# A change to a kernel

A Trainium2 kernel in raw Bass. Each change is traced through the code before it is run; then its result is given, and at the end why.

## The inputs

From the reference program:

~~~python
D_MODEL = 1024
BATCH = 1
SEQ = 1024
DEPTH = 2
DEC_BATCH = 8
DEC_SEQ = 4
PAST_LEN = 8192
PAGE_SIZE = 128
N_EVEN = (DEPTH + 1) // 2
N_ODD = DEPTH // 2
EPS = 1e-6
A_CH = 256
A_CONV = 31
B_HEAD_DIM = 64
B_HPG = 4
B_WINDOWS = (128, 512, 2048)
B_DILATIONS = (1, 4, 16)
B_GROUPS = 3
B_HEADS = B_GROUPS * B_HPG
B_SUB_WINDOW = 128
B_BLOCK = 128
N_BUCKETS = 32
MAX_DISTANCE = 2048
C_CH = 512
C_CONV = 3
D_CH = 512
D_GROUPS = 4
D_GROUP_CH = D_CH // D_GROUPS
D_CHUNK = 128
FFN_HIDDEN = -(-8 * D_MODEL // (3 * 256)) * 256
E_IN = 2 * A_CH + 3 * B_HEADS * B_HEAD_DIM
E_OUT_IN = A_CH + B_HPG * B_HEAD_DIM
O_IN = 3 * C_CH + 2 * D_CH
O_OUT_IN = C_CH + D_CH
kernel_name = "hybrid_confconv_dilattn_shortconv_gmlp_step"
~~~

The reference program's inputs, by name, type and shape:

~~~text
x_prompt: float32 [1, 1024, 1024]
x_sample: float32 [8, 4, 1024]
c_prompt: float32 [1, 1024]
c_sample: float32 [8, 1024]
state_a_conv: float32 [1, 8, 30, 256]
cache_b_kv0: float32 [1, 8, 128, 2, 4, 64]
cache_b_kv1: float32 [1, 8, 512, 2, 4, 64]
cache_b_kv2: float32 [1, 8, 2048, 2, 4, 64]
state_c_conv: float32 [1, 8, 2, 512]
rel_bias_table: float32 [32, 12]
ada_w: float32 [2, 1024, 6144]
ada_b: float32 [2, 6144]
norm_mix_g: float32 [2, 1024]
norm_ffn_g: float32 [2, 1024]
ffn_w_gate_up: float32 [2, 1024, 5632]
ffn_w_down: float32 [2, 2816, 1024]
final_norm_g: float32 [1024]
e_w_in: float32 [1, 1024, 2816]
a_conv_w: float32 [1, 31, 256]
a_conv_b: float32 [1, 256]
a_ln_g: float32 [1, 256]
a_ln_b: float32 [1, 256]
e_w_out: float32 [1, 512, 1024]
o_w_in: float32 [1, 1024, 2560]
c_conv_w: float32 [1, 3, 512]
c_conv_b: float32 [1, 512]
d_ln_g: float32 [1, 512]
d_ln_b: float32 [1, 512]
d_spatial_w: float32 [1, 4, 128, 128]
d_spatial_b: float32 [1, 4, 128]
o_w_out: float32 [1, 1024, 1024]
~~~

## The kernel

This version passes the check below. Parts that the changes do not touch are left out, as marked.

~~~python
from contextlib import ExitStack
from dataclasses import dataclass
import numpy as np
import concourse.bass as bass
from concourse import mybir
F32 = mybir.dt.float32
F32R = mybir.dt.float32r
ALU = mybir.AluOpType
ACT = mybir.ActivationFunctionType
AX_X = mybir.AxisListType.X
P = 128
D_MODEL = 1024
KT = D_MODEL // P
SEQ = 1024
NB, NS = 8, 4
S_TOK = NB * NS
TOK = SEQ + S_TOK
BLK = TOK // 3
# ... lines 19 to 21 left out
HPG, DH = 4, 64
# ... lines 23 to 27 left out
EPS = 1e-6
# ... lines 29 to 33 left out
V_ADA, V_MIX, V_FFN, V_FIN, V_AW, V_AB, V_ALG, V_ALB, V_CW, V_CB, V_DLG, V_DLB, V_ALL = (
# ... lines 35 to 41 left out
def shape_constants():
    ident = np.eye(P, dtype=np.float32)
# ... lines 44 to 64 left out
    own = (col_b[None] == row_b[:, None]) & (col_s[None] == row_s[:, None])
# ... lines 66 to 74 left out
    return {"other_step": other_step, "select": select, "ident": ident, "rel_prompt": prompt, "rel_sample": onehot, "mask_sample": mask, "row_step": steps,
            "pair_sum": np.tile(np.eye(S_TOK, 9, dtype=np.float32), (4, 1))}
# ... lines 77 to 131 left out
def make_plan():
# ... lines 133 to 148 left out
        items.append(Item(kind, weights=weights, col=col, unit=take("unit"),
                          big=take("big", 2 if kind == "project" else 8), **kw))
    def pieces(weights, col, **kw):
        made = []
# ... lines 153 to 160 left out
    def one(kind, count=0, **kw):
# ... lines 162 to 261 left out
    def down_pieces(weights, col, **kw):
        made = []
# ... lines 264 to 329 left out
def build_trunk(nc: bass.Bass, A: dict, O: dict):
# ... lines 331 to 341 left out
    R_MH, R_ML = region(4 * TILE4), region(4 * TILE4)
    R_W = region((NRAW + 2) * 8192)
    R_V = region(8192)
    R_T = region(KT * TILE4 // 2)
    def at(name, off, shape, dt=F32):
        return nc.alloc_sbuf_tensor_at(name, shape, dt, offset=off)[:]
    small = [top[0]]
    def keep(name, shape, dt=F32):
        size = (int(np.prod(shape[1:])) * 4 + 31) // 32 * 32
        small[0] += size
        return at(name, small[0] - size, shape, dt)
    x = at("x", R_X, [P, KT, TOK])
    h_hi = at("h_hi", R_HH, [P, KT, TOK], F32R)
    h_lo = at("h_lo", R_HL, [P, KT, TOK], F32R)
    mid_hi = at("mid_hi", R_MH, [P, 2, 2, TOK], F32R)
    mid_lo = at("mid_lo", R_ML, [P, 2, 2, TOK], F32R)
    w_raw = [at(f"w_raw{s}", R_W + 8192 * s, [P, 2048]) for s in range(NRAW)]
    w_lo = [at(f"w_lo{s}", R_W + 8192 * s, [P, 2048], F32R) for s in range(NRAW)]
    w_hi = [at(f"w_hi{s}", R_W + 8192 * (NRAW + s), [P, 2048], F32R) for s in range(2)]
    tmp = at("tmp", R_T, [P, 4, TOK])
# ... lines 362 to 369 stand in the diff
    mod = keep("mod", [P, 12, KT, 9])
    acc_s = keep("acc_s", [P, KT, S_TOK])
    new_qk = keep("new_qk", [P, 512])
# ... lines 373 to 410 left out
    bias = at("bias", R_T + 10624, [P, HPG, 256])
# ... lines 412 to 425 left out
    q_own = at("q_own", R_HL + 16896, [P, 4, 769])
    q_rows = at("q_rows", R_HL + 30496, [P, 6, 2, 4, 4])
# ... lines 428 to 433 stand in the diff
    ln_t = at("ln_t", R_ML, [P, 2, TOK])
    ws_raw = at("ws_raw", R_ML + 2 * TILE4, [P, 4, P])
# ... lines 436 to 440 left out
    nt = at("nt", R_MH, [P, KT, TOK])
# ... lines 442 to 446 left out
    d_o = nc.dram_tensor("scratch_o", (3, SEQ, 264), F32, kind="Internal").ap()
    d_kv = nc.dram_tensor("scratch_kv", (3, S_TOK, 512), F32, kind="Internal").ap()
    with ExitStack() as ctx:
# ... lines 450 to 461 left out
        def misc(q):
            return ps[:, misc_banks[misc_place[q][0]], :]
        def left(q):
            return misc_free[misc_place[q][0]]
        def sem(name):
            return ctx.enter_context(nc.semaphore(name))
        in_loaded, x_loaded, tabs_loaded = sem("in_loaded"), sem("x_loaded"), sem("tabs_loaded")
        raw_loaded = [sem(f"raw_loaded{s}") for s in range(NRAW)]
        w_hi_done, w_lo_done = sem("w_hi_done"), sem("w_lo_done")
        big_ready, misc_ready = sem("big_ready"), sem("misc_ready")
        big_free = [sem(f"big_free{s}") for s in range(2)]
        misc_free = [sem(f"misc_free{s}") for s in range(5)]
        dve_link, pool_link = sem("dve_link"), sem("pool_link")
        c_silu, consts_made, tab_made = sem("c_silu"), sem("consts_made"), sem("tab_made")
# ... lines 476 to 483 stand in the diff
        h_pool, h_dve = sem("h_pool"), sem("h_dve")
        ln_rs = sem("ln_rs")
        ln_sum, ln_sq, ln_sqsum, ln_scaled, ln_out = (
            sem("ln_sum"), sem("ln_sq"), sem("ln_sqsum"), sem("ln_scaled"), sem("ln_out"))
        mixed_hi, mixed_ready = sem("mixed_hi"), sem("mixed_ready")
        hid_hi, hid_lo = sem("hid_hi"), sem("hid_lo")
        st_packed, c_packed = sem("st_packed"), sem("c_packed")
        conv_step, st_stored = sem("conv_step"), sem("st_stored")
        bias_loaded, bias_fixed, k_stored, kv_stored = (
            sem("bias_loaded"), sem("bias_fixed"), sem("k_stored"), sem("kv_stored"))
        qk_half, sc_max, exp_done = sem("qk_half"), sem("sc_max"), sem("exp_done")
        o_stored = [sem(f"o_stored{s}") for s in range(4)]
        smp_loaded, sel_loaded, qw_zero, qw_made = sem("smp_loaded"), sem("sel_loaded"), sem("qw_zero"), sem("qw_made")
        cache_loaded = [sem(f"cache_loaded{s}") for s in range(3)]
        new_half, s_qked = sem("new_half"), sem("s_qked")
        s_max, s_exp, s_norm, v_used = sem("s_max"), sem("s_exp"), sem("s_norm"), sem("v_used")
        nat_loaded = [sem(f"nat_loaded{g}") for g in range(3)]
        comb_m, comb_e, comb_done = sem("comb_m"), sem("comb_e"), sem("comb_done")
        c_loaded, cpad_made, cst_stored, cconv_done = sem("c_loaded"), sem("cpad_made"), sem("cst_stored"), sem("cconv_done")
        d_loaded, wsT_made, wsS_loaded, vd_stored, yd_made = (
            sem("d_loaded"), sem("wsT_made"), sem("wsS_loaded"), sem("vd_stored"), sem("yd_made"))
        y_scaled, y_stored, caches_moved = sem("y_scaled"), sem("y_stored"), sem("caches_moved")
        def big_evacuated(e, t):
            e.wait_ge(big_free[t % 2], t // 2 + 1)
        def misc_evacuated(e, q):
            e.wait_ge(left(q), misc_place[q][1] + 1)
# ... lines 510 to 517 left out
        for it in dense_items:
# ... lines 519 to 524 left out
        ORDER = (2, 0, 1)
        TURN_OF_TILE = {n: 0 if n >= 6 else 1 if n < 2 else 2 for n in range(9)}
        OUT_ORDER = (6, 7, 8, 0, 1, 2, 3, 4, 5)
        def cols(turn):
            b = ORDER[turn]
# ... lines 530 to 541 stand in the diff
        x_tiles = [it.x for it in plan if it.kind == "x_in"]
        use_at = {(it.of or it).unit: i for i, it in enumerate(plan) if (it.of or it).unit is not None}
# ... lines 544 to 550 left out
        for i, it in enumerate(plan):
# ... lines 552 to 592 left out
        def _(sp):
# ... lines 594 to 620 left out
            def load_cache(c):
# ... lines 622 to 632 left out
                rows = [A[f"cache_b_kv{g}"][0, b, :, kv].rearrange("w h e -> w (h e)") for g in range(3)]
# ... lines 634 to 637 left out
            def store_tokens(g):
                made = [tokens_misc["tokens_v", g, 6], tokens_misc["tokens_v", g, 7], tokens_misc["tokens_new", g, 0]]
# ... lines 640 to 642 left out
                for kv, src in ((0, k_rows), (1, v_toks[g % 2])):
                    if g == 0:
                        sp.dma_start(dst[:, kv, :], src[:, 0 if kv == 0 else 7, :]).then_inc(k_stored, 16)
                    elif g == 1:
                        rows = src[:, 0:4, :] if kv == 0 else src[:, 1:8:2, :]
# ... lines 648 to 718 left out
        def _(act):
            def split_hi(u):
                r = raw_of[u]
                act.wait_ge(raw_loaded[r.slot], 16 * r.turn)
                if u >= 2:
                    act.wait_ge(*unit_end[u - 2])
                act.activation(w_hi[u % 2], w_raw[r.slot], ACT.Copy).then_inc(w_hi_done, 1)
            def evacuate(t, func, dst, **kw):
                act.wait_ge(big_ready, t + 1)
                return act.activation(blocks(dst), big(t)[:, :, 0:BLK], func, **kw).then_inc(big_free[t % 2], 1)
            def square0(k):
                if k >= 3:
                    act.wait_ge(sq0_summed, k - 2)
                dst = tmp[:, 2, 0:SEQ] if k == 0 else tmp[:, 3, 0:SEQ] if k % 2 else sq_first[:, 0:SEQ]
                act.activation(dst, x[:, k, 0:SEQ], ACT.Square).then_inc(sq0_made, 1)
# ... lines 734 to 742 stand in the diff
                    act.wait_ge(xn_made, 24 * n + 8 * turn + k + 1)
                    if turn == 0 and k == 0:
                        act.wait_ge(scales_made, n + 1)
                    shift, src, dst = mod[:, c, k, 0:1], nt[:, k, cols(turn)], h_hi[:, k, cols(turn)]
                    if k in LO_DVE:
                        act.activation(dst, src, ACT.Identity, bias=shift).then_inc(nhi_act, 1)
                    else:
                        act.activation(src, src, ACT.Identity, bias=shift).then_inc(aff_made, 1)
# ... lines 751 to 760 stand in the diff
            def exponents(g, i):
                step, nk = 16 * g + i, P * key_tiles(g, i // 2)
                act.wait_ge(sc_max, step + 1)
                for h in range(2):
                    o = o_rows[:, step % 4, :]
                    last = act.activation(sc[:, i % 2, h * nk:h * nk + nk], sc[:, i % 2, h * nk:h * nk + nk],
                                          ACT.Exp, bias=o[:, 130 + h:131 + h], accum_out=o[:, 128 + h:129 + h])
                last.then_inc(exp_done, 1)
            def leave(it, m):
# ... lines 770 to 776 left out
                elif it.role == "f_up":
                    big_evacuated(act, t)
                    act.activation(mid_hi[:, it.j % 2, m, :], tmp[:, m, :], ACT.Copy).then_inc(hid_hi, 1)
# ... lines 780 to 807 left out
            for it in plan:
# ... lines 809 to 813 left out
                elif it.kind == "ada":
# ... lines 815 to 819 left out
                    act.activation(ada_rows[rows_at(it.k)], misc(it.misc)[:, 0:256], ACT.Copy)\
                        .then_inc(left(it.misc), 1)
                elif it.kind == "x_in":
                    if it.k % 2:
                        act.wait_ge(big_ready, it.x + 1)
                        act.activation(x[:, it.k, 0:SEQ].rearrange("p (b n) -> p b n", b=2), big(it.x)[:, 0:2, :], ACT.Copy)
                        act.activation(x[:, it.k, SEQ:TOK], big(it.x)[:, 2, 0:S_TOK], ACT.Copy)\
                            .then_inc(big_free[it.x % 2], 1)
# ... lines 828 to 865 stand in the diff
                            act.wait_ge(big_ready, t + 1)
                            act.activation(y_rows[0:rows, m, :].rearrange("p (b n) -> p b n", b=2), big(t)[0:rows, 0:2, :],
                                           ACT.Copy).then_inc(big_free[t % 2], 1)
                elif it.kind == "project":
                    if it.first is None and it.unit + 1 in unit_end:
                        split_hi(it.unit + 1)
# ... lines 872 to 910 left out
                elif it.kind == "attend_store":
# ... lines 912 to 914 left out
                    rows = d_o[g][:, 132 * a:132 * a + 132]
# ... lines 916 to 938 left out
                elif it.kind == "ln_var":
# ... lines 940 to 944 left out
                    for m in range(it.nt):
                        act.wait_ge(ln_scaled, 2 if it.which == "a" else first + m + 1)
                        G, B = (V_ALG, V_ALB) if it.which == "a" else (V_DLG, V_DLB)
                        if it.which == "a":
                            act.activation(s if m == 0 else q, v[:, m, :], ACT.Silu, bias=vecs[:, B + m:B + m + 1],
                                           scale=vecs[:, G + m:G + m + 1]).then_inc(ln_out, 1)
                        else:
                            act.activation(v[:, m, :], v[:, m, :], ACT.Identity, bias=vecs[:, B + m:B + m + 1],
                                           scale=vecs[:, G + m:G + m + 1]).then_inc(ln_out, 1)
# ... lines 954 to 1006 left out
        def _(dve):
            link = [0]
            def own(ins):
                link[0] += 1
                ins.then_inc(dve_link, 1)
                dve.wait_ge(dve_link, link[0])
# ... lines 1013 to 1027 left out
            def residual(it, i):
                t, d = it.of.big + i, it.of
                dve.wait_ge(big_ready, t + 1)
                for bank, turn, m in parts(i):
                    c = cols(turn)
                    ins = dve.scalar_tensor_tensor(x[:, m, c], big(t)[:, bank, 0:c.stop - c.start],
                                                   mod[:, 6 * d.layer + d.gate, m, 0:1], x[:, m, c], ALU.mult, ALU.add)
                    if ORDER[turn] == 2:
                        ins = dve.tensor_tensor(acc_s[:, m, :], big(t)[:, bank, LAST:BLK], acc_s[:, m, :], ALU.add)
                ins.then_inc(big_free[t % 2], 1)
            def gate_sample(it):
                gate = mod[:, 6 * it.of.layer + it.of.gate, :, 1:9].unsqueeze(3).to_broadcast([P, KT, NB, NS])
                big_evacuated(dve, it.of.big + 2)
# ... lines 1041 to 1067 stand in the diff
                    .then_inc(affs_made, 1)
            def sample_low(it):
                dve.wait_ge(xs_hi, it.n + 1)
                dve.tensor_tensor(h_lo[:, :, SEQ:TOK], nt[:, :, SEQ:TOK], h_hi[:, :, SEQ:TOK].bitcast(F32), ALU.subtract)\
                    .then_inc(xs_lo, 1)
            def lows(it, turn, ks):
                c = cols(turn)
                for k in ks:
                    hi_made(dve, it.n, turn, k)
                    dve.scalar_tensor_tensor(h_lo[:, k, c], nt[:, k, c], mod[:, 6 * it.layer + 3 * it.which, k, 0:1],
                                             h_hi[:, k, c].bitcast(F32), ALU.add, ALU.subtract).then_inc(h_dve, 1)
            def scaled_and_low(it, turn):
                for k in range(0, KT, 2):
                    scaled(it, turn, (k, k + 1))
                    if k:
                        lows(it, turn, (k - 2,))
                lows(it, turn, (KT - 2,))
# ... lines 1085 to 1096 left out
            def leave(it, m):
# ... lines 1098 to 1142 left out
                if it.role == "f_up":
                    for m in range(2):
                        dve.wait_ge(hid_hi, hidden_done(it, m))
                        low(mid_lo[:, it.j % 2, m, :], mid_hi[:, it.j % 2, m, :], tmp[:, m, :]).then_inc(hid_lo, 1)
                if it.role == "c_out":
                    for m in range(2):
                        dve.wait_ge(mixed_hi, 4 + 2 * it.j + m + 1)
                        ins = low(mid_lo[:, it.j, m, :], mid_hi[:, it.j, m, :], tmp[:, m, :])
                    ins.then_inc(mixed_ready, 1)
            for it in plan:
                if it.kind == "setup":
# ... lines 1154 to 1159 stand in the diff
                    dve.tensor_copy(vecs[:, 0:V_ALL], misc(it.vec)[:, 0:V_ALL]).then_inc(left(it.vec), 1)
                    dve.wait_ge(misc_ready, it.c + 1)
                    c_tile = misc(it.c)[:, 0:9 * KT].rearrange("p (k c) -> p k c", k=KT)
                    dve.tensor_copy(cs[:, :, 0:9], c_tile).then_inc(left(it.c), 1)
                    dve.wait_ge(tabs_loaded, 16 * 6)
                    dve.wait_ge(misc_ready, it.ext + 1)
                    own(dve.tensor_copy(st_fm, misc(it.ext)[:, 0:2 * NB * EXT_A]))
                    dve.tensor_copy(tab_s, tab.rearrange("k (g h) -> k g h", g=3).unsqueeze(3)
                                    .to_broadcast([N_BUCKETS, 3, HPG, S_TOK])).then_inc(left(it.ext), 1)
                    dve.tensor_copy(tab_b[0:N_BUCKETS], tab.unsqueeze(2).to_broadcast([N_BUCKETS, 12, P])).then_inc(tab_made, 1)
                elif it.kind == "x_in":
                    if it.k % 2 == 0:
                        dve.wait_ge(big_ready, it.x + 1)
                        dve.tensor_copy(x[:, it.k, 0:SEQ].rearrange("p (b n) -> p b n", b=2), big(it.x)[:, 0:2, :])
                        dve.tensor_copy(x[:, it.k, SEQ:TOK], big(it.x)[:, 2, 0:S_TOK]).then_inc(big_free[it.x % 2], 1)
                    if it.k:
                        add_square(it.k - 1)
                elif it.kind == "rel":
# ... lines 1178 to 1181 left out
                    for n in range(2):
# ... lines 1183 to 1191 left out
                        dve.engine_nop().then_inc(left(q), 1)
                elif it.kind == "ada_out":
# ... lines 1194 to 1196 left out
                    dve.tensor_tensor(mod[:, 6 * layer + cb // 4, 2 * (cb % 4):2 * (cb % 4) + 2, :],
                                      misc(it.misc)[:, 0:18].rearrange("p (m c) -> p m c", m=2),
                                      vecs[:, col:col + 2].unsqueeze(2).to_broadcast([P, 2, 9]), ALU.add)\
                        .then_inc(left(it.misc), 1)
                elif it.kind == "norm":
# ... lines 1202 to 1231 stand in the diff
                            scaled(it, 0, (0, 1))
# ... lines 1233 to 1255 stand in the diff
                        dve.wait_ge(big_ready, t + 1)
                        dve.tensor_copy(y_rows[0:rows, m, :].rearrange("p (b n) -> p b n", b=2), big(t)[0:rows, 0:2, :])\
                            .then_inc(big_free[t % 2], 1)
                    for i in range(8):
# ... lines 1260 to 1266 stand in the diff
                        elif i == 5:
# ... lines 1268 to 1275 stand in the diff
                    root(it, 2)
                    finals(2, range(KT))
                    for i in range(2, 9, 2):
                        rows_out(i)
                elif it.kind == "project":
                    for m in range(2):
                        leave(it, m)
                elif it.kind == "part":
                    if it.k == KT - 1:
                        leave(it.of, it.m)
                elif it.kind == "a_state":
                    for m in range(2):
                        big_evacuated(dve, by_role["a_lin", 0].big + m)
                    dve.tensor_copy(st_fm.rearrange("p (m b t) -> p m b t", m=2, b=NB), ext_s[:, :, :, NS:NS + EXT_A])\
                        .then_inc(st_packed, 1)
                elif it.kind == "conv":
# ... lines 1292 to 1295 left out
                    for sample in range(2):
# ... lines 1297 to 1302 left out
                        else:
                            dve.wait_ge(conv_step, 4 * (k - 1) + 2 * m + sample + 1)
                            ins = dve.scalar_tensor_tensor(dst, src, w, dst, ALU.mult, ALU.add)
                        ins.then_inc(conv_step, 1)
                elif it.kind == "c_conv":
# ... lines 1308 to 1315 left out
                    for k in range(C_CONV):
                        for m in range(2):
                            w = vecs[:, V_CW + 4 * k + 2 * it.j + m:V_CW + 4 * k + 2 * it.j + m + 1]
                            for sample in range(2):
# ... lines 1320 to 1326 left out
                                else:
                                    dve.wait_ge(cconv_done, before - 4 + 2 * m + sample + 1)
                                    ins = dve.scalar_tensor_tensor(dst, src, w, dst, ALU.mult, ALU.add)
# ... lines 1330 to 1342 left out
                elif it.kind == "attend_qk":
# ... lines 1344 to 1354 left out
                    ins = dve.tensor_tensor(s, misc(q)[:, 0:2 * nk].rearrange("p (h k) -> p h k", h=2),
# ... lines 1356 to 1366 left out
                elif it.kind == "ln_sum":
# ... lines 1368 to 1375 left out
                    for m in range(1, it.nt):
                        ins = dve.tensor_tensor(s, v[:, 0, :] if m == 1 else s, v[:, m, :], ALU.add)
# ... lines 1378 to 1380 left out
                elif it.kind == "ln_mean":
# ... lines 1382 to 1384 left out
                    for m in range(it.nt):
                        ins = dve.scalar_tensor_tensor(blocks(v[:, m, :]), big(it.big)[:, :, 0:BLK], -float(D_MODEL // C),
# ... lines 1387 to 1426 left out
                elif it.kind == "s_soft":
# ... lines 1428 to 1436 left out
                    ins = dve.tensor_tensor(p_s[:, 0:P], T[:, 0, 0:P], bias_s[:, 0, 0:P], ALU.add)
                    for g in (1, 2):
                        for st in range(NS):
                            at_ = P * (4 * g - 3 + st)
                            ins = dve.scalar_tensor_tensor(p_s[:, at_:at_ + P], T[:, g, P * st:P * st + P],
# ... lines 1442 to 1457 left out
                elif it.kind == "comb":
                    rows = nat.rearrange("p g n a c -> p g (n a) c")
# ... lines 1460 to 1464 left out
                    for g in range(3):
                        ins = dve.tensor_tensor(C[:, 1 + g], C[:, 0], rows[:, g, :, 130:132], ALU.subtract)
                    ins.then_inc(comb_m, 1)
                    dve.wait_ge(comb_e, 1)
                    for g in range(3):
                        ins = dve.tensor_tensor(C[:, 4 + g], C[:, 1 + g], rows[:, g, :, 128:130], ALU.mult)
# ... lines 1471 to 1474 left out
                    for g in range(3):
                        ins = dve.tensor_tensor(C[:, 1 + g], C[:, 1 + g], C[:, 7], ALU.mult)
                    own(ins)
                    O_ = [rows[:, g, :, 0:128].rearrange("p n (h d) -> p n h d", h=2) for g in range(3)]
                    for g in range(3):
                        ins = dve.tensor_tensor(O_[g], O_[g], C[:, 1 + g].unsqueeze(3).to_broadcast([P, 16, 2, DH]), ALU.mult)
# ... lines 1481 to 1483 left out
                elif it.kind == "s_out":
                    dve.wait_ge(misc_ready, it.misc + 1)
                    acc = misc(it.misc)[:, 0:128].rearrange("p (a h t) -> p a h t", a=2, h=2)
# ... lines 1487 to 1555 left out
        def _(pool):
            link = [0]
            def own(ins):
                link[0] += 1
                ins.then_inc(pool_link, 1)
                pool.wait_ge(pool_link, link[0])
# ... lines 1562 to 1569 left out
            def move_caches(b):
                for g in range(3):
                    W = WINDOWS[g]
                    src = A[f"cache_b_kv{g}"][0, b, NS:W].rearrange("w k h e -> (w k h e)")
# ... lines 1574 to 1587 stand in the diff
                    hi_made(pool, it.n, turn, k)
                    pool.tensor_tensor(h_lo[:, k, c], nt[:, k, c], h_hi[:, k, c].bitcast(F32), ALU.subtract).then_inc(h_pool, 1)
# ... lines 1590 to 1595 left out
            for it in plan:
# ... lines 1597 to 1604 left out
                elif it.kind == "rel":
# ... lines 1606 to 1614 left out
                    misc_evacuated(pool, it.rels)
                    pool.dma_start(d_bias, bias_s0.rearrange("p g n -> p (g n)")).then_inc(rel_stored, 16)
                elif it.kind == "norm":
                    pool.wait_ge(rel_stored, 32)
                    for turn in range(3):
                        lows(it, turn, (1, 3, 5, 7))
                        if turn == 0:
                            split_lo(1)
# ... lines 1623 to 1636 stand in the diff
                elif it.kind == "part":
                    if it.splits and it.of.unit + 1 in unit_end:
# ... lines 1639 to 1703 left out
        def _(pe):
# ... lines 1705 to 1707 left out
            def misc_slot(q):
                if misc_place[q][1]:
                    pe.wait_ge(left(q), misc_place[q][1])
# ... lines 1711 to 1731 left out
            def project_as_made(u, t, it):
# ... lines 1733 to 1740 left out
                for turn in range(3):
                    for k0 in (0, 4):
                        for m in range(2):
                            if turn == 0 and k0 == 0:
                                big_slot(t + m)
                            for k in range(k0, k0 + 4):
                                if m == 0:
                                    hi_made(pe, n, turn, k)
                                    if turn == 0 and k == 0:
# ... lines 1750 to 1758 stand in the diff
                        for m in range(2):
# ... lines 1760 to 1765 stand in the diff
                halves = [w.rearrange("p (k n) -> p k n", k=2) for w in (w_hi[u % 2], w_lo[raw_of[u].slot])]
                for i in range(8):
                    big_slot(t + i)
                    for bank, turn, m in parts(i):
                        c = slice(ORDER[turn] * BLK, ORDER[turn] * BLK + BLK)
                        for k in range(2):
# ... lines 1772 to 1790 stand in the diff
                halves = [w.rearrange("p (k n) -> p k n", k=2) for w in (w_hi[u % 2], w_lo[raw_of[u].slot])]
                for n in range(KT) if only is None else (only,):
# ... lines 1793 to 1799 left out
            for it in plan:
# ... lines 1801 to 1843 left out
                elif it.kind == "ada":
# ... lines 1845 to 1849 left out
                    for k in range(KT):
                        j = S_TOK * (k % 4)
                        mm = pe.matmul(misc(it.misc)[j:j + S_TOK, 0:256], cs[:, k, :], w[:, k, :],
                                       start=(k < 4), stop=(k >= 4), skip_group_check=True)
                    mm.then_inc(misc_ready, 1)
                elif it.kind == "ada_out":
                    misc_evacuated(pe, ada_misc[it.k])
                    misc_slot(it.misc)
                    for m in range(2):
                        mm = pe.matmul(misc(it.misc)[:, 9 * m:9 * m + 9], ada_rows[rows_at(it.k)][:, m * P:m * P + P], pair_sum,
# ... lines 1860 to 1867 stand in the diff
                        pe.wait_ge(hid_lo, hidden_done(d, 1))
                    else:
                        pe.wait_ge(mixed_ready, d.ready)
                    if d.src in ("mid", "hidden"):
                        down_blocks(it, mid_hi[:, d.slot], mid_lo[:, d.slot])
                    else:
# ... lines 1874 to 1881 stand in the diff
                                if k == 0:
                                    pe.wait_ge(y_scaled, 8 * (TURN_OF_TILE[n] + 1))
                                mm = pe.transpose(big(t)[0:rows, k // 4, (k % 4) * P:(k % 4) * P + P],
                                                  nt[:, k, n * P:n * P + rows], ident)
# ... lines 1886 to 2046 left out
                elif it.kind == "s_out":
                    misc_slot(it.misc)
                    acc = misc(it.misc)[:, 0:128].rearrange("p (a r) -> p a r", a=2)
# ... lines 2050 to 2057 left out
                    for b in range(NB):
                        for a in range(2):
                            out = acc[:, a, :].rearrange("p (h t) -> p h t", h=2)[:, :, 16 * (b % 2) + b // 2:16 * (b % 2) + 16:4]
                            mm = pe.matmul(out, o_sum[:, b // 2, 256 * (b % 2) + P * a:256 * (b % 2) + P * a + P],
                                           select[:, a, b % 2, :], start=False, stop=(b == NB - 1 and a == 1),
                                           skip_group_check=True)
# ... lines 2064 to 2096 left out
                elif it.kind == "spatial":
                    pe.wait_ge(ln_out, 2 + 4)
                    for n in range(9):
                        q, rows = it.tok + n, P if n < 8 else S_TOK
# ... lines 2101 to 2121 left out
def kernel(**inputs):
# ... lines 2123 to 2126 left out
    for name, a in {**inputs, **shape_constants()}.items():
        a = np.ascontiguousarray(a)
        arrays[f"in_{name}"] = a
        A[name] = nc.dram_tensor(f"in_{name}", a.shape, mybir.dt.from_np(a.dtype), kind="ExternalInput").ap()
# ... lines 2131 to 2135 left out
~~~

## The check

Each version is built for the chip and then run in the instruction-level simulator with its race detector on. The run must end, and the outputs must be finite and agree with the reference within bounds. A version can fail by a data race, a semaphore race, a deadlock, NaN or inf, wrong values, a read of memory that it has not written, or a refusal by the build. The simulator fills memory that was never written with NaN and refuses most reads of bytes that still belong to an earlier tile.

## Change 1, to the kernel above

~~~diff
--- before.py
+++ after.py
@@ -362,8 +362,8 @@
     ident = keep("ident_sb", [P, P])
     mean_w = keep("mean_w", [P, P])
     pair_sum = keep("pair_sum_sb", [P, 9])
-    vecs = keep("vecs", [P, V_ALL + 2])
-    warm = vecs[:, V_ALL + 1:V_ALL + 2]
+    vecs = keep("vecs", [P, V_ALL + 3])
+    warm, eps_root = vecs[:, V_ALL + 1:V_ALL + 2], vecs[:, V_ALL + 2:V_ALL + 3]
     eps = vecs[:, V_ALL:V_ALL + 1]
     cs = keep("cs", [P, KT, S_TOK])
     small_cs = small[0] - 1024
@@ -428,6 +428,10 @@
     comb = at("comb", R_HL + 29312, [P, 8, 16, 2])
     other_step = at("other_step", R_HL + 30336, [P, NS])
     select = at("select", R_HL + 30368, [P, 2, 2, 2 * NS])
+    squares_sb = tmp.rearrange("p k n -> p (k n)").rearrange("p (s n) -> p s n", n=BLK)
+    parts_sb = at("parts_sb", R_V, [P, 2, BLK])
+    diag = at("diag", R_V + 2816, [88, 2, 4, 88])
+    roots = at("roots", R_V + 5632, [88, 2, 2, 4])
     cext_p = at("cext_p", R_T + 2 * TILE4, [P, 2, EXT_C + SEQ])
     cext_s = at("cext_s", small_cs, [P, 2, NB, EXT_C + NS])
     u_fm = at("u_fm", R_MH, [P, 4, TOK])
@@ -476,8 +480,9 @@
         rel_stored, x_stored = sem("rel_stored"), sem("x_stored")
         x_back = [sem(f"x_back{s}") for s in range(2)]
         sq0_made, sq0_summed = sem("sq0_made"), sem("sq0_summed")
-        sq_made, sq_summed, sqs_summed, xn_made = sem("sq_made"), sem("sq_summed"), sem("sqs_summed"), sem("xn_made")
-        rs_made = sem("rs_made")
+        sq_made, sqs_made, xs_added, xn_made = sem("sq_made"), sem("sqs_made"), sem("xs_added"), sem("xn_made")
+        mean_parts, part_copied, mean_made = sem("mean_parts"), sem("part_copied"), sem("mean_made")
+        root_made, diag_made = sem("root_made"), sem("diag_made")
         scales_made, aff_made, affs_made = sem("scales_made"), sem("aff_made"), sem("affs_made")
         nhi_act = sem("nhi_act")
         xs_hi, xs_lo = sem("xs_hi"), sem("xs_lo")
@@ -530,12 +535,10 @@
             return slice(b * BLK, SEQ if b == 2 else b * BLK + BLK)
         def parts(i):
             return [(j % 3, j // KT, j % KT) for j in range(3 * i, 3 * i + 3)]
-        def sums(n, turn, m):
-            return 21 * (n - 1) + 7 * turn + m
         def sq_tile(n, turn, m):
-            c = (sums(n, turn, m) - 1) % 6
-            return tmp[:, 2, cols(turn)] if m == 0 else \
-                tmp[:, c // 3, BLK * (c % 3):BLK * (c % 3) + cols(turn).stop - cols(turn).start]
+            return squares_sb[:, (8 * turn + m) % 12, 0:cols(turn).stop - cols(turn).start]
+        def norm_turn(n, turn):
+            return 3 * n + turn + 1
         def rows_at(k):
             return 0 if k < 8 else 1 if k < 24 else 2
         ada_outs = [it for it in plan if it.kind == "ada_out"]
@@ -734,9 +737,15 @@
             def squares(it, i):
                 big_evacuated(act, it.of.big + i)
                 for bank, turn, m in parts(i):
-                    if m and sums(it.n, turn, m) > 6:
-                        act.wait_ge(sq_summed, sums(it.n, turn, m) - 6)
+                    if 8 * turn + m >= 12:
+                        act.wait_ge(mean_parts, norm_turn(it.n, (8 * turn + m - 12) // 8))
                     act.activation(sq_tile(it.n, turn, m), x[:, m, cols(turn)], ACT.Square).then_inc(sq_made, 1)
+            def sample_squares(it):
+                act.wait_ge(xs_added, it.n)
+                act.activation(squares_sb[:, 0:8, SEQ - 2 * BLK:BLK], x[:, :, SEQ:TOK], ACT.Square).then_inc(sqs_made, 1)
+            def copy_parts(it, turn):
+                act.wait_ge(mean_parts, norm_turn(it.n, turn))
+                act.activation(parts_sb[:, turn % 2, :], misc(it.misc + turn)[:, 0:BLK], ACT.Copy).then_inc(part_copied, 1)
             def highs(it, turn, ks):
                 n, c = it.n, 6 * it.layer + 3 * it.which
                 for k in ks:
@@ -751,10 +760,9 @@
                         act.wait_ge(aff_made, 12 * n + 4 * turn + k // 2 + 1)
                         act.activation(dst, src, ACT.Copy).then_inc(nhi_act, 1)
             def root(it, turn):
-                q, b = it.misc + turn, ORDER[turn]
-                act.wait_ge(misc_ready, q + 1)
-                act.activation(tmp[:, 3, b * BLK:b * BLK + BLK], misc(q)[:, 0:BLK], ACT.Sqrt, bias=eps[:, 0:1])\
-                    .then_inc(rs_made, 1)
+                act.wait_ge(mean_made, norm_turn(it.n, turn))
+                act.activation(roots[:, turn % 2, 0, :], misc(it.misc + turn)[0:88, 384:388], ACT.Sqrt,
+                               bias=eps_root[0:88], scale=2.0 ** -20).then_inc(root_made, 1)
             def sample_high(it):
                 act.wait_ge(affs_made, it.n + 1)
                 act.activation(h_hi[:, :, SEQ:TOK], nt[:, :, SEQ:TOK], ACT.Copy).then_inc(xs_hi, 1)
@@ -828,38 +836,46 @@
                     big_evacuated(act, it.x)
                     square0(it.k)
                 elif it.kind == "norm":
-                    for turn in range(3):
-                        root(it, turn)
+                    copy_parts(it, 0)
+                    root(it, 0)
+                    copy_parts(it, 1)
+                    root(it, 1)
                     sample_high(it)
-                    for turn in range(3):
-                        highs(it, turn, range(KT))
-                        if turn == 0:
-                            split_hi(1)
+                    highs(it, 0, range(KT))
+                    split_hi(1)
+                    copy_parts(it, 2)
+                    root(it, 2)
+                    highs(it, 1, range(KT))
+                    highs(it, 2, range(KT))
                 elif it.kind == "bound":
                     act.activation(warm, eps[:, 0:1], ACT.Sqrt)
                     if it.of.unit + 1 in unit_end:
                         split_hi(it.of.unit + 1)
                     for i in range(8):
+                        if i == 3:
+                            sample_squares(it)
+                            copy_parts(it, 0)
+                        elif i == 4:
+                            root(it, 0)
                         squares(it, i)
-                        if i == 4:
-                            root(it, 0)
-                        elif i == 6:
-                            root(it, 1)
                         if it.role == "norm":
-                            if i == 4:
+                            if i == 5:
                                 highs(it, 0, (0, 1))
-                            elif i == 5:
                                 sample_high(it)
                             elif i == 6:
                                 highs(it, 0, (2, 3))
+                        if i == 6:
+                            copy_parts(it, 1)
+                    root(it, 1)
                     if it.role == "norm":
                         highs(it, 0, (4, 5, 6, 7))
-                        root(it, 2)
+                    copy_parts(it, 2)
+                    root(it, 2)
+                    if it.role == "norm":
                         split_hi(it.of.unit + 2)
                         highs(it, 1, range(KT))
                         highs(it, 2, range(KT))
                     else:
-                        root(it, 2)
                         for i in range(1, 9, 2):
                             t, m = it.out + i, OUT_ORDER[i]
                             rows = P if m < 8 else S_TOK
@@ -1041,27 +1057,34 @@
                 big_evacuated(dve, it.of.big + 1)
                 own(dve.tensor_tensor(acc_s.rearrange("p k (b s) -> p k b s", b=NB),
                                       acc_s.rearrange("p k (b s) -> p k b s", b=NB), gate, ALU.mult))
-                own(dve.tensor_tensor(x[:, :, SEQ:TOK], x[:, :, SEQ:TOK], acc_s, ALU.add))
-            def sample_squares(it):
-                own(dve.tensor_tensor(acc_s, x[:, :, SEQ:TOK], x[:, :, SEQ:TOK], ALU.mult))
-                dve.tensor_reduce(tmp[:, 2, SEQ:TOK], acc_s.rearrange("p k s -> p s k"), AX_X, ALU.add).then_inc(sqs_summed, 1)
-                dve.wait_ge(sqs_summed, it.n + 1)
+                dve.tensor_tensor(x[:, :, SEQ:TOK], x[:, :, SEQ:TOK], acc_s, ALU.add).then_inc(xs_added, 1)
+                dve.wait_ge(xs_added, it.n)
                 own(dve.memset(acc_s, 0.0))
             def root(it, turn):
-                c = slice(ORDER[turn] * BLK, ORDER[turn] * BLK + BLK)
-                dve.wait_ge(rs_made, 3 * it.n + turn + 1)
-                dve.reciprocal(tmp[:, 3, c], tmp[:, 3, c]).then_inc(left(it.misc + turn), 1)
-                misc_evacuated(dve, it.misc + turn)
+                r = roots[:, turn % 2]
+                dve.wait_ge(root_made, norm_turn(it.n, turn))
+                own(dve.reciprocal(r[:, 1, :], r[:, 0, :]))
+                dve.tensor_tensor(diag[:, turn % 2], ident[0:88, 0:88].unsqueeze(1).to_broadcast([88, 4, 88]),
+                                  r[:, 1, :].unsqueeze(2).to_broadcast([88, 4, 88]), ALU.mult).then_inc(diag_made, 1)
+            def rooted(it, turn):
+                dve.wait_ge(misc_ready, it.misc + turn + 1)
+            def root_used(it, turn, made):
+                dve.wait_ge(*made)
+                dve.engine_nop().then_inc(left(it.misc + turn), 1)
             def scaled(it, turn, ks):
                 c = cols(turn)
+                if 0 in ks:
+                    rooted(it, turn)
                 for k in ks:
                     dve.scalar_tensor_tensor(nt[:, k, c], x[:, k, c], mod[:, 6 * it.layer + 3 * it.which + 1, k, 0:1],
-                                             tmp[:, 3, c], ALU.mult, ALU.mult).then_inc(xn_made, 1)
+                                             misc(it.misc + turn)[:, 0:c.stop - c.start], ALU.mult, ALU.mult).then_inc(xn_made, 1)
+                if KT - 1 in ks:
+                    root_used(it, turn, (xn_made, 24 * it.n + 8 * turn + KT))
             def sample_affine(it):
                 c = 6 * it.layer + 3 * it.which
                 s = nt[:, :, SEQ:TOK].rearrange("p k (b s) -> p k b s", b=NB)
                 own(dve.tensor_tensor(nt[:, :, SEQ:TOK], x[:, :, SEQ:TOK],
-                                      tmp[:, 3, SEQ:TOK].unsqueeze(1).to_broadcast([P, KT, S_TOK]), ALU.mult))
+                                      misc(it.misc)[:, SEQ - 2 * BLK:BLK].unsqueeze(1).to_broadcast([P, KT, S_TOK]), ALU.mult))
                 dve.wait_ge(scales_made, it.n + 1)
                 own(dve.tensor_tensor(s, s, mod[:, c + 1, :, 1:9].unsqueeze(3).to_broadcast([P, KT, NB, NS]), ALU.mult))
                 dve.tensor_tensor(s, s, mod[:, c, :, 1:9].unsqueeze(3).to_broadcast([P, KT, NB, NS]), ALU.add)\
@@ -1154,6 +1177,7 @@
                     own(dve.memset(cs, 0.0))
                     dve.memset(mean_w, 1.0 / D_MODEL)
                     dve.memset(eps, EPS)
+                    dve.memset(eps_root, EPS / 2 ** 20)
                     dve.memset(tab_b[N_BUCKETS:N_BUCKETS + 1, :, :], 1.0)
                     dve.memset(acc_s, 0.0).then_inc(consts_made, 1)
                     dve.wait_ge(misc_ready, it.vec + 1)
@@ -1202,30 +1226,28 @@
                     for t in x_tiles:
                         big_evacuated(dve, t)
                     add_square(KT - 1)
-                    sample_squares(it)
+                    own(dve.tensor_tensor(acc_s, x[:, :, SEQ:TOK], x[:, :, SEQ:TOK], ALU.mult))
+                    own(dve.tensor_reduce(tmp[:, 2, SEQ:TOK], acc_s.rearrange("p k s -> p s k"), AX_X, ALU.add))
+                    dve.memset(acc_s, 0.0).then_inc(sq0_summed, 1)
                     scales(it)
                     root(it, 0)
+                    root(it, 1)
                     dve.wait_ge(scales_made, it.n + 1)
                     dve.wait_ge(rel_stored, 32)
                     scaled(it, 0, (0, 1))
                     sample_affine(it)
-                    scaled(it, 0, (2, 3))
-                    lows(it, 0, (0,))
+                    scaled(it, 0, (2, 3, 4, 5, 6, 7))
+                    lows(it, 0, (0, 2, 4, 6))
                     sample_low(it)
-                    scaled(it, 0, (4, 5))
-                    lows(it, 0, (2,))
-                    scaled(it, 0, (6, 7))
-                    lows(it, 0, (4, 6))
-                    for turn in (1, 2):
-                        root(it, turn)
-                        scaled_and_low(it, turn)
+                    scaled_and_low(it, 1)
+                    root(it, 2)
+                    scaled_and_low(it, 2)
                 elif it.kind == "bound" and it.role == "norm":
                     scales(it)
                     for i in range(8):
                         residual(it, i)
                         if i == 2:
                             gate_sample(it)
-                            sample_squares(it)
                         elif i == 4:
                             root(it, 0)
                             dve.wait_ge(scales_made, it.n + 1)
@@ -1233,23 +1255,28 @@
                         elif i == 5:
                             sample_affine(it)
                             scaled(it, 0, (2, 3))
-                    scaled(it, 0, (4, 5, 6, 7))
+                        elif i == 6:
+                            scaled(it, 0, (4, 5, 6, 7))
+                    root(it, 1)
                     if it.n == 3:
                         dve.wait_ge(vd_stored, 16)
                     lows(it, 0, (0, 2, 4, 6))
                     sample_low(it)
                     big_evacuated(dve, it.of.big + 5)
-                    for turn in (1, 2):
-                        if turn == 2:
-                            big_evacuated(dve, it.of.big + 7)
-                        root(it, turn)
-                        scaled_and_low(it, turn)
+                    scaled_and_low(it, 1)
+                    big_evacuated(dve, it.of.big + 7)
+                    root(it, 2)
+                    scaled_and_low(it, 2)
                 elif it.kind == "bound":
                     def finals(turn, ks):
                         c = slice(cols(turn).start, ORDER[turn] * BLK + BLK)
+                        if 0 in ks:
+                            rooted(it, turn)
                         for k in ks:
-                            dve.scalar_tensor_tensor(nt[:, k, c], x[:, k, c], vecs[:, V_FIN + k:V_FIN + k + 1], tmp[:, 3, c],
-                                                     ALU.mult, ALU.mult).then_inc(y_scaled, 1)
+                            dve.scalar_tensor_tensor(nt[:, k, c], x[:, k, c], vecs[:, V_FIN + k:V_FIN + k + 1],
+                                                     misc(it.misc + turn)[:, 0:BLK], ALU.mult, ALU.mult).then_inc(y_scaled, 1)
+                        if KT - 1 in ks:
+                            root_used(it, turn, (y_scaled, 8 * turn + KT))
                     def rows_out(i):
                         t, m = it.out + i, OUT_ORDER[i]
                         rows = P if m < 8 else S_TOK
@@ -1260,7 +1287,6 @@
                         residual(it, i)
                         if i == 2:
                             gate_sample(it)
-                            sample_squares(it)
                         elif i == 4:
                             root(it, 0)
                             finals(0, (0, 1))
@@ -1268,8 +1294,8 @@
                             finals(0, (2, 3, 4))
                         elif i == 6:
                             finals(0, (5, 6, 7))
+                    root(it, 1)
                     big_evacuated(dve, it.of.big + 5)
-                    root(it, 1)
                     finals(1, range(KT))
                     rows_out(0)
                     big_evacuated(dve, it.of.big + 7)
@@ -1574,14 +1600,6 @@
                     dst = O[f"kv{g}_sample"][0, b, 0:W - NS].rearrange("w k h e -> (w k h e)")
                     pool.dma_start(dst.rearrange("(n c) -> n c", c=2048), src.rearrange("(n c) -> n c", c=2048))\
                         .then_inc(caches_moved, 16)
-            def add_squares(it, i):
-                for bank, turn, m in parts(i):
-                    if m:
-                        pool.wait_ge(sq_made, 24 * (it.n - 1) + 8 * turn + m + 1)
-                        if sums(it.n, turn, m) > 1:
-                            pool.wait_ge(sq_summed, sums(it.n, turn, m) - 1)
-                        acc = tmp[:, 2, cols(turn)]
-                        pool.tensor_tensor(acc, acc, sq_tile(it.n, turn, m), ALU.add).then_inc(sq_summed, 1)
             def lows(it, turn, ks):
                 c = cols(turn)
                 for k in ks:
@@ -1623,14 +1641,10 @@
                 elif it.kind == "bound":
                     if it.of.unit + 1 in unit_end:
                         split_lo(it.of.unit + 1)
-                    for i in range(8):
-                        add_squares(it, i)
-                        if i == 6 and it.role == "norm":
-                            if it.n == 3:
-                                pool.wait_ge(vd_stored, 16)
-                            lows(it, 0, (1, 3))
                     if it.role == "norm":
-                        lows(it, 0, (5, 7))
+                        if it.n == 3:
+                            pool.wait_ge(vd_stored, 16)
+                        lows(it, 0, (1, 3, 5, 7))
                         lows(it, 1, (1, 3, 5, 7))
                         split_lo(it.of.unit + 2)
                         lows(it, 2, (1, 3, 5, 7))
@@ -1750,9 +1764,13 @@
                                         pe.wait_ge(xs_hi, n + 1)
                                 products(turn, 0, k, m)
                                 products(turn, 1, k, m)
-                    if turn == 0 and it.kind == "bound":
-                        mean_square(it, 2)
+                            if turn == 0 and k0 == 0 and m == 0 and it.kind == "bound":
+                                root_spread(it, 1)
+                    if turn == 0:
+                        mean_parts_of(it, 2)
                     for k in range(KT):
+                        if turn == 0 and k == 4:
+                            mean_of(it, 2)
                         lo_made(pe, n, turn, k)
                         if turn == 0 and k == 0:
                             pe.wait_ge(xs_lo, n + 1)
@@ -1760,6 +1778,8 @@
                             mm = products(turn, 2, k, m)
                             if turn == 2 and k == KT - 1:
                                 mm.then_inc(big_ready, 1)
+                    if turn == 0:
+                        root_spread(it, 2)
             def down_blocks(it, x_hi, x_lo):
                 u, t = it.of.unit, it.of.big
                 pe.wait_ge(w_lo_done, u + 1)
@@ -1772,19 +1792,43 @@
                             for n, (s, xt) in enumerate(((0, x_hi), (0, x_lo), (1, x_hi))):
                                 mm = pe.matmul(big(t + i)[:, bank, 0:BLK], halves[s][:, k, m * P:m * P + P], xt[:, k, c],
                                                start=(k == 0 and n == 0), stop=(k == 1 and n == 2))
+                        if (turn, m) == (1, 4):
+                            mean_parts_of(it, 0)
+                        elif (turn, m) == (2, 0):
+                            root_spread(it, 0)
                     mm.then_inc(big_ready, 1)
-                    if i in (4, 6):
-                        mean_square(it, (i - 4) // 2)
-            def mean_square(it, turn):
+                    if i == 4:
+                        mean_of(it, 0)
+                    elif i == 6:
+                        mean_parts_of(it, 1)
+                    elif i == 7:
+                        mean_of(it, 1)
+            def mean_parts_of(it, turn):
                 q, b = it.misc + turn, ORDER[turn]
+                misc_slot(q)
                 if it.kind == "norm":
-                    pe.wait_ge(sq0_summed, 7)
+                    pe.wait_ge(sq0_summed, 8)
+                    mm = pe.matmul(misc(q)[:, 0:BLK], mean_w, tmp[:, 2, b * BLK:b * BLK + BLK], start=True, stop=True)
                 else:
-                    pe.wait_ge(sq_summed, sums(it.n, turn, 7))
-                if b == 2:
-                    pe.wait_ge(sqs_summed, it.n + 1)
-                misc_slot(q)
-                pe.matmul(misc(q)[:, 0:BLK], mean_w, tmp[:, 2, b * BLK:b * BLK + BLK], start=True, stop=True).then_inc(misc_ready, 1)
+                    pe.wait_ge(sq_made, 24 * (it.n - 1) + 8 * turn + 8)
+                    if b == 2:
+                        pe.wait_ge(sqs_made, it.n)
+                    for m in range(KT):
+                        j = S_TOK * (m % 4)
+                        mm = pe.matmul(misc(q)[j:j + S_TOK, 0:BLK], mean_w[:, 0:S_TOK], squares_sb[:, (8 * turn + m) % 12, :],
+                                       start=(m < 4), stop=(m >= 4), skip_group_check=True)
+                mm.then_inc(mean_parts, 1)
+            def mean_of(it, turn):
+                pe.wait_ge(part_copied, norm_turn(it.n, turn))
+                rows = S_TOK if it.kind == "norm" else P
+                for j in range(4):
+                    mm = pe.matmul(misc(it.misc + turn)[0:88, 384 + j:385 + j], parts_sb[0:rows, turn % 2, 88 * j:88 * j + 88],
+                                   pair_sum[0:rows, 0:1], start=True, stop=True)
+                mm.then_inc(mean_made, 1)
+            def root_spread(it, turn):
+                pe.wait_ge(diag_made, norm_turn(it.n, turn))
+                pe.matmul(misc(it.misc + turn)[:, 0:BLK], mean_w[0:88, :], diag[:, turn % 2].rearrange("p j t -> p (j t)"),
+                          start=True, stop=True).then_inc(misc_ready, 1)
             def down(u, t, x_hi, x_lo, only=None):
                 if only in (None, 0):
                     pe.wait_ge(w_lo_done, u + 1)
@@ -1860,8 +1904,12 @@
                                        start=True, stop=True)
                     mm.then_inc(misc_ready, 1)
                 elif it.kind == "norm":
-                    for turn in range(3):
-                        mean_square(it, turn)
+                    mean_parts_of(it, 0)
+                    mean_parts_of(it, 1)
+                    for turn in range(2):
+                        mean_of(it, turn)
+                    for turn in range(2):
+                        root_spread(it, turn)
                 elif it.kind == "bound":
                     d = it.of
                     if d.src == "hidden":
@@ -1874,8 +1922,14 @@
                         down_blocks(it, h_hi[:, 2 * d.slot:2 * d.slot + 2, :], h_lo[:, 2 * d.slot:2 * d.slot + 2, :])
                     if it.role == "final":
                         for i, n in enumerate(OUT_ORDER):
-                            if i == 3:
-                                mean_square(it, 2)
+                            if i == 1:
+                                root_spread(it, 1)
+                            elif i == 2:
+                                mean_parts_of(it, 2)
+                            elif i == 3:
+                                mean_of(it, 2)
+                            elif i == 5:
+                                root_spread(it, 2)
                             t, rows = it.out + i, P if n < 8 else S_TOK
                             big_slot(t)
                             for k in range(KT):
~~~

### Trace

1. The hunks, in diff order:
 - `vecs` gains a column, `eps_root`. New views: `squares_sb` (12 slots of 352 over `tmp`), `parts_sb`, `diag` and `roots` in R_V.
 - `sqs_summed`, `rs_made` and `sq_summed` go. `sqs_made`, `xs_added`, `mean_parts`, `part_copied`, `mean_made`, `root_made` and `diag_made` come.
 - `sums` goes, `sq_tile` uses 12 slots, and `norm_turn` is 3n+turn+1.
 - ScalarE: `squares` waits on `mean_parts`; `sample_squares` and `copy_parts` are new; `root` reads 88 partitions of PSUM columns 384:388; the norm and bound schedules are reordered.
 - VectorE: `gate_sample` signals `xs_added`; `root` builds `diag`; `rooted` and `root_used` are new; `scaled`, `finals` and `sample_affine` read the misc bank; setup writes `eps_root`; schedules are reordered.
 - GpSimd: `add_squares` is removed.
 - TensorE: `mean_square` becomes `mean_parts_of`, `mean_of` and `root_spread`, placed in `down_blocks`, `project_as_made`, norm and the final transposes.

2. Space and shapes. `tmp` has 4·1056 = 4224 columns, which is 12·352. `parts_sb` takes 2·352·4 = 2816 bytes, `diag` runs from 2816 to 5632, and `roots` takes 64 bytes to 5696, inside 8192. `vecs` grows by at most 32 bytes. Other R_V users are in left-out lines and are not guessed at.

3. Arithmetic. `mean_parts_of` puts two k's on each 32-row quadrant: start for m<4, accumulate for m>=4. The Trainium skill's PSUM page says `first_mm` clears only the quadrants written, so the four groups do not disturb each other. Column 0 of `pair_sum` has ones at rows 0, 32, 64 and 96, so `mean_of` sums the quadrants into 88 tokens per j. Norm uses 32 rows, so only row 0 is selected, which already holds the full mean. Sqrt with scale 2^-20 and bias EPS/2^20 gives rms/1024; its reciprocal is 1024/rms; `mean_w` of 1/1024 brings it back to 1/rms. Values agree.

4. Operands. `scaled` and `finals` take one PSUM tensor (misc) and one SBUF tensor on VectorE; `diag` has SBUF inputs at partition 0. Legal. `eps_root` is written at setup before `consts_made`. ScalarE reads it after `mean_made`, whose chain goes back through `sq0_summed` on VectorE. Closed.

5. `sq0_summed`: the earlier wait was for 7, from `add_square` for k=1..7. The new `memset(acc_s, 0.0).then_inc(sq0_summed, 1)` makes 8, matching `pe.wait_ge(sq0_summed, 8)`. The reduce before it is in `own`, so the sample sums have landed.

6. Are squares slots reused early? Turn 1 m=4 is index 12, slot 0, and waits `mean_parts` of turn 0; index 20 is slot 8 and waits turn 1. Sample columns 320:352 of slots 0 to 7 are written at i=3, before index 12 arrives at i=4. PE waits both `sq_made` and `sqs_made`. Closed.

7. Double buffers. `parts_sb[0]` is rewritten in turn 2 after ScalarE has waited for turn 0's `mean_made`, so PE's read is over. `roots[0]` is rewritten after turn 2's `mean_made`, which PE issues after waiting for turn 0's `diag_made`. `diag[0]` is rewritten after `rooted` of turn 0. All ordered.

8. Does the normal bound progress? PE at i=4 does `mean_parts_of(it, 0)`, needing squares from i<=2 and `sample_squares`, which needs `xs_added` from VectorE after residual 2. ScalarE at i=3 copies the parts; PE does `mean_of`; ScalarE roots at i=4; VectorE roots after residual 4; PE spreads at (2,0) in i=5, whose slot needs only residual 3. Turn 1: parts after i=6, mean after i=7, spread inside the project. Turn 2: parts and mean in project turn 0, where ScalarE's copy follows `highs(it, 0, ...)` and its root precedes `highs(it, 1, ...)`. `root_spread(it, 2)` waits for VectorE, which first finishes `scaled_and_low(it, 1)`; that needs the turn 1 spread, already issued, and ScalarE's turn 1 highs. No cycle.

9. The norm item. PE issues both parts, both means, both spreads; ScalarE alternates copy and root. `part_copied` 2 needs `mean_made` 1, which PE gives first. Turn 2 follows the pattern of step 8. No cycle.

10. The final bound. For each i, PE runs the inserted call, then `big_slot(t)`, then transposes. The inserts are spread(1) at i=1, parts(2) at i=2, mean(2) at i=3, spread(2) at i=5. VectorE runs residuals 0 to 7, `root(it, 1)`, `finals(1, range(KT))`, `rows_out(0)`, `root(it, 2)`, `finals(2, range(KT))`, then `for i in range(2, 9, 2): rows_out(i)`. ScalarE empties odd i only, after `root(it, 2)`.

11. First trips. i=0: tile 6 needs `y_scaled` 8, given by `finals(0, ...)`. i=1: the turn 1 spread lets `finals(1)` run. i=2: slot out+2 needs out+0, emptied by `rows_out(0)`. i=3: `mean_of(it, 2)` is issued before `big_slot(out+3)`, so ScalarE's root finishes and it empties out+1. Tile 0 needs `y_scaled` 16, given.

12. Middle trip, i=4. Can PE get slot out+4? There are two big slots, per `big_free[t % 2]`, so out+4 overwrites out+2. Only VectorE's `rows_out(2)` frees it. That stands after `finals(2, range(KT))`, which begins with `rooted(it, 2)`: `dve.wait_ge(misc_ready, it.misc + turn + 1)`, that is it.misc+3. The increment comes from `root_spread(it, 2)`, placed at `elif i == 5`, behind i=4 on PE's own queue. `mean_parts_of` and `mean_of` no longer increment `misc_ready`.

13. Can anything else break the ring? ScalarE never frees an even tile, and no later misc item precedes on PE. The Trainium skill's TensorE page says matmuls stay in program order; only weight loads move ahead. In the old code the turn 2 matmul with its `misc_ready` increment sat at i=3, ahead of this slot. The body of `big_slot` is left out, but `big_evacuated` and the two semaphores fix the reuse distance at two tiles.

14. Forecast: the values and the buffer reuse look sound. In the last item PE waits at i=4 for out+2 to empty, VectorE waits for the turn 2 spread before emptying it, and the spread is queued at i=5. This holds on every schedule, so the run should hang there. A race over unseen R_V users is only possible and ranks below it.

Verdict before the run: it deadlocks (chance of passing: 5 in 100).

### Result

The version deadlocked.

~~~text
DeadlockException: Deadlock detected!
simulate(): machine quiescent with 19 timeline(s) still parked — deadlock:
  core 0 I-22217: parked on SemWait { wait: SyncWait { sync_type: semaphore, id: 111, ant_name: Some("big_free1"), wait_mode: sem_ge_imm, wait_value: Some(188), wait_reg: None }, receive_overhead_ns: 12 }
  core 0 I-22282: parked on SemWait { wait: SyncWait { sync_type: semaphore, id: 96, ant_name: Some("barrier_Pool_Activation_PE_DVE_SP_gather"), wait_mode: sem_ge_imm, wait_value: Some(4), wait_reg: None }, receive_overhead_ns: 8 }
  core 0 I-2371: parked on SemWait { wait: SyncWait { sync_type: semaphore, id: 108, ant_name: Some("big_ready"), wait_mode: sem_ge_imm, wait_value: Some(379), wait_reg: None }, receive_overhead_ns: 8 }
  core 0 I-5203: parked on SemWait { wait: SyncWait { sync_type: semaphore, id: 109, ant_name: Some("misc_ready"), wait_mode: sem_ge_imm, wait_value: Some(379), wait_reg: None }, receive_overhead_ns: 7 }
[cut]
~~~

## Trying a fix

Step 12 found this: `big_free1` at 188 is PE's slot for tile 377, i=4; `misc_ready` 379 is VectorE's `rooted(it, 2)`; `big_ready` 379 is ScalarE's tile 378. A repair can issue `root_spread(it, 2)` before `big_slot(t)` at i=4 and after `mean_of(it, 2)`.

~~~diff
--- before.py
+++ after.py
@@ -1929,5 +1929,5 @@
                             elif i == 3:
                                 mean_of(it, 2)
-                            elif i == 5:
+                            elif i == 4:
                                 root_spread(it, 2)
                             t, rows = it.out + i, P if n < 8 else S_TOK
~~~

At i=4 the spread waits only for `diag_made`. VectorE reaches it through `rows_out(0)`, whose tile is ready, and ScalarE's root needs only `mean_of(it, 2)`, issued at i=3. Then `finals(2, ...)` runs and `rows_out(2)` frees the slot. Later slots are freed in turn. No semaphore count or buffer changes. The remaining risk is a wrong value or an R_V overlap in left-out lines, which the hang hid; the other items had already run. Chance of passing: 88 in 100.

The patched version passed the check.

The run confirms that issuing the spread ahead of the slot of i=4 cures the deadlock, in the simulator only; the patched version was not run on a chip. It keeps the whole change and gives up only the transposes of i=4 ahead of the spread, an order that could not complete. Directly after `mean_of(it, 2)` at i=3 would also do. The engines given to tiles 377 and 378 are inferred: the message names none, and the body of `big_slot` is left out.

## Why change 1 failed

An increment queued behind a slot wait cannot be what that slot's release depends on. The rule comes from the code's own waits on in-order queues. In the kernel before the change the turn 2 matmul carried its `misc_ready` increment at i=3, ahead of that slot. The cycle holds on any schedule, so a chip would hang too (not run).

The trace in hindsight. The forecast was right. Steps 10 to 12 decided it, and they hold. The patch alters what step 12 called "placed at `elif i == 5`". Step 7 is incomplete: it follows index 0 of each buffer within one item only. Step 11's "ScalarE's root finishes and it empties out+1" fits the parked waits: PE went past the slot of i=3 and stopped at that of i=4, `big_free1` at 188, and ScalarE had gone on to wait for tile 378, i=5. The body of `big_slot` is left out, and step 13 said so; the printed `big_free[t % 2]` carries the two-slot distance. The patched version settles the doubt about other R_V users for the simulator only, since it keeps the same buffers; step 14 named them as a possible race, and that version shows none.

To carry over. When a change moves an increment later on one engine's queue, list the waits now ahead of it on that queue, slot waits included, and check that none of them can be met only after that increment, whether directly or through another engine.
